# A change to a kernel

A Trainium2 kernel in raw Bass. Each change is traced through the code before it is run; then its result is given, and at the end why.

## The inputs

From the reference program:

~~~python
D_MODEL = 2048
BATCH = 1
SEQ = 256
DEPTH = 2
CHUNK = 64
EXPAND = 2
D_INNER = EXPAND * D_MODEL
HEAD_DIM = 128
N_HEADS = D_INNER // HEAD_DIM
N_LEFT_CHUNKS = 8
BAND = (N_LEFT_CHUNKS + 1) * CHUNK
REL_CLIP = 256
N_REL = 2 * REL_CLIP + 1
Q_BLOCK = 128
N_A_LAYERS = DEPTH // 2
N_B_LAYERS = DEPTH - N_A_LAYERS
EPS = 1e-6
NEG_INF = -1e30
N_META = 16
D_MIX = D_MODEL
CONV_W = D_MIX // 4
CONV_K = 31
HEAD_DIM_2 = 64
N_HEADS_2 = (D_MIX // 2) // HEAD_DIM_2
N_KV = 4
GROUP = N_HEADS_2 // N_KV
ATT_W = N_HEADS_2 * HEAD_DIM_2
KV_W = N_KV * HEAD_DIM_2
WINDOW = 128
BLOCK = 128
ROT_DIM = HEAD_DIM_2 // 4
ROPE_THETA = 500000.0
LRU_W = D_MIX // 4
LRU_HEADS = 8
LRU_HEAD_DIM = LRU_W // LRU_HEADS
LRU_CONV_K = 4
LRU_C = 8.0
IN_WIDTHS = (CONV_W, CONV_W, CONV_W,
             ATT_W, KV_W, KV_W, ATT_W,
             LRU_W, LRU_W)
IN_TOTAL = sum(IN_WIDTHS)
OUT_IN = CONV_W + ATT_W + LRU_W
LN_EPS = 1e-5
DEEPNORM_ALPHA = (2.0 * DEPTH) ** 0.25
NEG_INF_2 = -1e30
def setup_inputs(seed=0):
    out = dict(first_inputs(seed))
    for name, value in second_inputs(seed + 1).items():
        if name != "x":
            out[name + "_2"] = value
    return out
def setup_inputs(seed=0):
    import zlib
    import numpy as np
    out = dict(_drawn_inputs(seed))
    spreads = {}
    factors = {'a_norm': 8.0,
     'a_rel_bias': 8.0,
     'kv_norm': 8.0,
     'f_w': 2.912,
     'b_norm': 8.0,
     'final_norm': 2.888,
     'ln_in_g_2': 2.863,
     'conv_dw_b_2': 8.0,
     'conv_ln_g_2': 52.633,
     'conv_ln_b_2': 52.553,
     'conv_pw_b_2': 38.531,
     'attn_sinks_2': 48.367,
     'lru_conv_b_2': 8.0,
     'lru_ba_2': 200.0,
     'lru_bx_2': 64.0,
     'ln_in_b_2': 4.008}
    for name, (base, spread) in spreads.items():
        noise = np.random.default_rng([zlib.crc32(name.encode()), seed]).standard_normal(out[name].shape)
        drawn = base * np.exp(spread * noise) if base else spread * noise
        out[name] = __import__('jax').numpy.asarray(drawn.astype(out[name].dtype))
    for name, factor in factors.items():
        out[name] = (out[name] * factor).astype(out[name].dtype)
    return out
~~~

## The kernel

This version passes the check below. Parts that the changes do not touch are left out, as marked.

~~~python
from contextlib import ExitStack
import concourse.bass as bass
from concourse import mybir
import numpy as np
F32 = mybir.dt.float32
F32R = mybir.dt.float32r
ALU = mybir.AluOpType
ACT = mybir.ActivationFunctionType
AX_X = mybir.AxisListType.X
P = 128
D = 2048
KT = D // P
S = 256
META = 16
T = S + META
# ... lines 16 to 18 left out
UNIT_N = 256
PIECES = 4
PK = KT // PIECES
QKVG = 4
OUT_N = D // UNIT_N
# ... lines 24 to 29 left out
UNITS_ATT = QKVG * PAIRS
# ... lines 31 to 57 left out
def shape_constants():
# ... lines 59 to 69 left out
    meta = np.zeros((P, META), np.float32)
# ... lines 71 to 115 left out
        self.engine, self.sem, self.base, self.done = engine, sem, 0, 0
# ... lines 117 to 122 left out
VECTORS = ["a_norm", "b_norm", "kv_norm", "final_norm", "ln_in_g_2", "ln_in_b_2"]
def part_of(w, s, shape):
    return w[:, s, 0:1, :] if shape == "tile" else w[:, s, :, 0:P]
def build_program(nc, io, const_at):
    with ExitStack() as ctx:
        def sb(name, shape, dt=F32):
            return ctx.enter_context(nc.sbuf_tensor(name, shape, dt))
        def sem(name):
            return ctx.enter_context(nc.semaphore(name))
        w_raw = sb("w_raw", [P, PIECES, PK, UNIT_N])
        w_hi = sb("w_hi", [P, PIECES, PK, UNIT_N], F32R)
        w_lo = sb("w_lo", [P, PIECES, PK, UNIT_N], F32R)
        operand = sb("operand", [P, 4 * KT * T], F32R)
        x_res = sb("x_res", [P, KT, T])
        scratch = sb("scratch", [P, 17730])
        consts = sb("consts", [P, 2 * P])
        gains = sb("gains", [P, len(VECTORS) * KT])
        eps = sb("eps", [P, 2])
        proj = ctx.enter_context(nc.psum_tensor("proj", [P, 4, 512], F32))
        ps_s = ctx.enter_context(nc.psum_tensor("ps_s", [P, 2, 512], F32))
        ps_t = ctx.enter_context(nc.psum_tensor("ps_t", [P, 2, 512], F32))
        cum_dram = nc.dram_tensor("cumulative_log_forget", (HEADS, S), F32).ap()
        ident, ones = consts[:, 0:P], consts[:, P:2 * P]
        x1 = x_res[:, :, META:T]
# ... lines 147 to 152 left out
        q_t, k_t, v_t, g_t = qkvg
# ... lines 154 to 156 left out
        scores = one.take(2, 384)
        p_t = one.take(2, 384)
        v_tok = one.take(2, S)
# ... lines 160 to 162 left out
        rstd, rstd_column = norm_rstd[:, 0:S], norm_rstd[:, S:S + 2]
# ... lines 164 to 170 left out
        before = p_t.rearrange("p a b -> p (a b)")
# ... lines 172 to 222 left out
        ln_mu, ln_mean, ln_root, ln_rstd, ln_spare = (stats[:, n, :] for n in range(5))
        ln_sums = stats[:, 6:8, :]
        ln_sq = [stats[:, 8:12, :], stats[:, 12:16, :]]
        meta_in = scratch[0:META, 0:D]
# ... lines 227 to 231 left out
        pieces_split = sem("pieces_split")
        pieces_used = sem("pieces_used")
        half_copied = sem("half_copied")
        proj_free = sem("proj_free")
# ... lines 236 to 243 left out
        x_updated = sem("x_updated")
# ... lines 245 to 248 left out
        rstd_ready = sem("rstd_ready")
        scaled = sem("scaled")
# ... lines 251 to 269 left out
        exp_done = sem("exp_done")
        recip_ready = sem("recip_ready")
# ... lines 272 to 278 stand in the diff
        og_done = sem("og_done")
        og_hi = sem("og_hi")
        og_split = sem("og_split")
        dve_step = sem("dve_step")
        out_stored = sem("out_stored")
        meta_landed = sem("meta_landed")
# ... lines 285 to 290 stand in the diff
        rows_turned = sem("rows_turned")
        rows_copied = sem("rows_copied")
        ln_summable = sem("ln_summable")
        ln_summed = sem("ln_summed")
        ln_mu_ready = sem("ln_mu_ready")
        centred = sem("centred")
# ... lines 297 to 357 left out
        def gain(vector, k):
            column = VECTORS.index(vector) * KT + k
            return gains[:, column:column + 1]
# ... lines 361 to 363 left out
        def _(sp):
            def load_unit(unit, w, row0, column):
                for s in range(PIECES):
                    sp.wait_ge(pieces_split, unit * PIECES + s + 1)
                    rows = w[row0 + s * PK * P:row0 + (s + 1) * PK * P, :]
                    src = rows.rearrange("(k p) n -> p k n", p=P)[:, :, bass.ds(column, UNIT_N)]
                    sp.dma_start(w_raw[:, s], src).then_inc(raw_landed[s], 16)
# ... lines 371 to 375 left out
            def load_pair(phase, i, last):
                unit = UNIT0[phase] + QKVG * i
                n = pair0[phase] + i
                sp.wait_ge(bias_ready, n + 1)
# ... lines 380 to 384 left out
                sp.dma_start(bias_raw, src).then_inc(bias_landed, 16)
# ... lines 386 to 390 left out
            for phase in phases:
                if phase == "A":
                    load_unit(1, w_of[phase][1], 0, 0)
                else:
                    for c in (0, 1):
                        load_unit(UNIT0[phase] + c, w_of[phase][c], 0, 0)
                    sp.wait_ge(cum_copied, 1)
                    sp.dma_start(cum_dram, cum_row).then_inc(cum_stored, 16)
                    sp.wait_ge(cum_stored, 16)
# ... lines 400 to 402 left out
                with sp.Fori(0, OUT_N) as j:
                    for half in range(2):
                        load_unit(UNIT0[phase] + UNITS_ATT + 2 * j + half, w_out_of[phase], half * D, j * UNIT_N)
# ... lines 406 to 412 stand in the diff
                sp.dma_start(dst, io["shape_constants"][:, at:at + n]).then_inc(consts_2_in, 16)
            w_in = io["w_in_2"].rearrange("l d n -> (l d) n")
            w_out = io["w_out_2"].rearrange("l d n -> (l d) n")
            def load_rows(unit, w, row0, column, first=0):
                for s in range(PIECES):
                    sp.wait_ge(pieces_split, unit * PIECES + s + 1)
                    rows = w[bass.ds(row0 + (s + first) % PIECES * PK * P, PK * P), :]
                    src = rows.rearrange("(k p) n -> p k n", p=P)[:, :, bass.ds(column, UNIT_N)]
                    sp.dma_start(w_raw[:, s], src).then_inc(raw_landed[s], 16)
            with sp.Fori(0, DEPTH) as l:
                u0 = UNIT_2 + UNITS_2 * l
                sp.wait_ge(affine_act, 4 * l + 4)
                sp.wait_ge(affine_pool, 4 * l + 4)
# ... lines 426 to 441 left out
                for s in range(PIECES):
                    sp.wait_ge(pieces_split, (u0 + U_LRU) * PIECES + s + 1)
                    src = io["lru_blocks"][bass.ds(l, 1)].rearrange("a p t n -> p (a t) n")
                    sp.dma_start(w_raw[:, s, 0:1], src[:, s:s + 1, :]).then_inc(raw_landed[s], 16)
                load_columns(U_RGATE, COL["r_gate"], 2)
                for s in range(PIECES):
                    sp.wait_ge(pieces_split, (u0 + U_PW) * PIECES + s + 1)
                    src = io["conv_pw_w_2"][bass.ds(l, 1)].rearrange("a (k p) n -> p (a k) n", p=P)
                    sp.dma_start(w_raw[:, s, :, 0:P], src[:, :, s * P:(s + 1) * P]).then_inc(raw_landed[s], 16)
# ... lines 451 to 453 left out
            for c in range(4):
                for t in range(2):
                    sp.wait_ge(copied_out_dve if t == 0 else copied_out_act, c + 1)
                    sp.dma_start(io["out"][0, t * P:(t + 1) * P, c * 512:(c + 1) * 512],
                                 out_rows[:, t, c * 512:(c + 1) * 512]).then_inc(out_stored, 16)
            sp.wait_ge(out_stored, 16 * 8)
        @block.gpsimd
        def _(pool):
            pool.wait_ge(consts_in, 16 * 7)
            for phase in phases:
                if phase == "B":
                    pool.wait_ge(cum_copied, 1)
                with pool.Fori(0, PAIRS) as i:
# ... lines 467 to 470 left out
                    if phase == "B":
                        m = pool.tensor_copy(cum_pair, cum[:, :, bass.ds(2 * i, 2)]).then_inc(cum_picked, 1)
# ... lines 473 to 477 left out
                    else:
                        for t, cols, keys in ((0, slice(0, P), P), (1, slice(P, 384), S)):
                            m = pool.tensor_tensor(bias[:, :, cols], bias_raw[:, :, 0:keys],
                                                   cum_pair[:, t, :].unsqueeze(2).to_broadcast([P, 2, keys]), ALU.add)
                        m.then_inc(decay_ready, 1)
                        pool.wait_ge(decay_ready, i + 1)
# ... lines 484 to 497 stand in the diff
                    rows = slice(4 * c + 2, 4 * c + 4)
                    over_rows = [a[:, rows].unsqueeze(2).to_broadcast([P, 2, T]) for a in (g, b)]
                    pool.tensor_tensor(x_res[:, rows, :], x_res[:, rows, :], over_rows[0], ALU.mult).then_inc(affine_scaled, 1)
                    pool.wait_ge(affine_scaled, 4 * n + c + 1)
# ... lines 502 to 508 stand in the diff
                def divide_by_sums(i):
                    pool.wait_ge(recip_2_ready, PAIRS_2 * l + i + 1)
                    for rows, dst, part_sums, width in ((P, s2[:, :, 0:144], sums_2[:, 0, :], 144),
                                                        (P, s2[:, :, 146:418], sums_2[:, 1, :], T),
                                                        (META, sm[0:META, :, 0:META], sums_2[0:META, 2, :], META)):
# ... lines 514 to 517 left out
                pool.wait_ge(proj_free, OUTPUT_2 + OUTPUTS_2 * l + U_RX + 1 + 3)
# ... lines 519 to 532 left out
                pool.wait_ge(proj_free, OUTPUT_2 + OUTPUTS_2 * l + O_LRU + 3 + 3)
# ... lines 534 to 537 left out
        def _(act):
            act.sem_inc(s_added, 1)
            act.sem_inc(o_2_taken, 1)
            def split_hi(unit, s):
                piece = unit * PIECES + s
                act.wait_ge(raw_landed[s], 16 * unit + 16)
                act.wait_ge(pieces_used, piece + 1)
                act.activation(w_hi[:, s], w_raw[:, s], ACT.Copy).then_inc(hi_ready, 1)
            def copy_half(last_unit, output, bank):
# ... lines 547 to 552 stand in the diff
            def h_his(vector, dst, pairs):
                for pair_of_tiles in pairs:
                    for k in (2 * pair_of_tiles, 2 * pair_of_tiles + 1):
                        m = act.activation(dst[:, k, 0:S], x1[:, k, :], ACT.Identity, scale=gain(vector, k))
# ... lines 557 to 560 left out
            act.dma_start(vec_rows[0:len(VECTORS) * KT, :], io["norm_rows"]).then_inc(early_in, 16)
# ... lines 562 to 568 left out
            for j in range(KT // 2):
# ... lines 570 to 575 left out
                act.activation(squares, x1[:, 2 * j:2 * j + 2, :], ACT.Square).then_inc(squared, 1)
# ... lines 577 to 579 left out
            act.activation(fw_hi[:], fw, ACT.Copy).then_inc(fw_hi_ready, 1)
            def gated_hi(og0, c):
                act.wait_ge(og_done, og0 + 2 * c + 3)
                act.activation(gated[:, 4 * c:4 * c + 4, 0:S], og[:, 4 * c:4 * c + 4, :], ACT.Copy).then_inc(og_hi, 1)
            def pair(phase, i, last):
                n = pair0[phase] + i
                unit = UNIT0[phase] + QKVG * i
                output = OUTPUT0[phase] + QKVG * i
                for s in range(PIECES):
                    split_hi(unit + 2, s)
# ... lines 590 to 596 stand in the diff
                for h in range(2):
                    for t, (a, b) in enumerate(((0, P), (P, 384))):
                        act.activation(scores[:, h, a:b], scores[:, h, a:b], ACT.Exp, bias=row_max[:, t, h:h + 1],
# ... lines 600 to 603 left out
                    gated_hi(pair0[phase], 0)
                    gated_hi(pair0[phase], 1)
# ... lines 606 to 612 stand in the diff
                        split_hi(unit + 5, s)
                    copy_half(unit + 4, output + 4, 0)
            for phase in phases:
                r = phases.index(phase)
                if phase == "B":
                    h_his("b_norm", h_q, range(0, 4))
                root_of(r)
                if phase == "B":
                    h_his("b_norm", h_q, range(4, 8))
                    act.wait_ge(gate_exp_in, 1)
                    act.activation(gate_t, gate_u, ACT.Exp, scale=-1.0).then_inc(gate_exp, 1)
# ... lines 624 to 629 stand in the diff
                unit = UNIT0[phase] + UNITS_ATT
                og0 = pair0[phase]
# ... lines 632 to 635 left out
                def out_update(phase, j, bank, last=False):
                    unit = UNIT0[phase] + UNITS_ATT + 2 * j
                    output = OUTPUT0[phase] + UNITS_ATT + j
                    copy_half(unit + 1, output, bank)
                    act.wait_ge(x_updated, 8 * phases.index(phase) + j + 1)
                    if last and phase == "A":
                        h_his("kv_norm", h_kv, (7,))
                    act.activation(squares, x1[:, bass.ds(2 * j, 2), :], ACT.Square).then_inc(squared, 1)
# ... lines 644 to 656 left out
                if phase == "A":
                    act.wait_ge(pieces_used, PIECES * (u + 2))
                for s in range(PIECES):
                    if phase == "A":
                        h_his("kv_norm", h_kv, (2 * s, 2 * s + 1) if s < 3 else (6,))
# ... lines 662 to 670 stand in the diff
                        act.wait_ge(ln_sq_used, 4 * n + c - 1)
                    act.activation(ln_sq[c % 2], x_res[:, 4 * c:4 * c + 4, :], ACT.Square).then_inc(ln_squared, 1)
                act.wait_ge(ln_mean_ready, n + 1)
                act.activation(ln_root, ln_mean, ACT.Sqrt).then_inc(ln_root_ready, 1)
                def affine(c):
                    act.wait_ge(ln_scaled, 4 * n + c + 1)
                    for k in (4 * c, 4 * c + 1):
                        m = act.activation(x_res[:, k, :], x_res[:, k, :], ACT.Identity, scale=g[:, k:k + 1], bias=b[:, k:k + 1])
                    m.then_inc(affine_act, 1)
                affine(0)
                for c in range(4):
                    if c < 3:
                        affine(c + 1)
                    act.wait_ge(affine_act, 4 * n + c + 1)
# ... lines 685 to 691 stand in the diff
                act.activation(dst, proj[:, 2 * bank:2 * bank + 2, 0:T], ACT.Copy, scale=scale).then_inc(proj_free, 1)
            def hi_of(dst, src):
                act.activation(dst, src, ACT.Copy).then_inc(y_hi_ready, 1)
            with act.Fori(0, DEPTH) as l:
                u0 = UNIT_2 + UNITS_2 * l
                o0 = OUTPUT_2 + OUTPUTS_2 * l
                for j in range(4):
                    for s in range(PIECES):
                        split_hi(u0 + j + 1, s)
                    if j == 0:
                        act.wait_ge(exp_lam_in, l + 1)
                        act.activation(small[:, 1, :], small[:, 0, :], ACT.Exp, scale=-1.0).then_inc(exp_lam, 1)
                    copy_output(u0 + j, o0 + j, j % 2, slots[:, 2 * j:2 * j + 2, :], 0.5)
                act.wait_ge(proj_free, o0 + 4 + 2)
# ... lines 706 to 722 left out
                def split_part_hi(unit, s, shape):
                    act.wait_ge(raw_landed[s], 16 * unit + 16)
                    act.wait_ge(pieces_used, unit * PIECES + s + 1)
                    act.activation(part_of(w_hi, s, shape), part_of(w_raw, s, shape), ACT.Copy).then_inc(hi_ready, 1)
                def copy_turned(i):
                    act.wait_ge(turned_2, PAIRS_2 * l + i + 1)
                    act.activation(pt2, ps_t[:, :, 0:384], ACT.Copy).then_inc(pt2_ready, 1)
                def copy_head_outputs(i):
                    act.wait_ge(o_2_done, PAIRS_2 * l + i + 1)
                    act.activation(att[:, i, :], ps_t[:, 0, 0:T], ACT.Copy).then_inc(o_2_taken, 1)
                for i in range(PAIRS_2):
                    j = U_RX + i
                    u, o = u0 + j, o0 + j
                    if i == 7:
                        act.wait_ge(c_summed, l + 1)
                        act.wait_ge(rc_tap, 8 * l + 8)
                        act.activation(c_stat[:, 0, :], ps_s[:, 0, 0:T], ACT.Copy, scale=1.0 / CONV_D).then_inc(c_mu_ready, 1)
# ... lines 740 to 767 left out
                for t in range(CT):
                    split_hi(u0 + U_RGATE, t)
                    act.wait_ge(proj_free, o0 + O_LRU + t + 2)
                    bank = t % 2
# ... lines 772 to 805 left out
                for s in range(PIECES):
                    split_hi(u + 1, s)
                    act.wait_ge(proj_free, o + s + 2)
                    act.activation(conv[:, s, :], proj[:, 2 * (s % 2), 0:T], ACT.Identity,
                                   bias=vec[:, VEC["conv_pw_b"] + s:VEC["conv_pw_b"] + s + 1]).then_inc(proj_free, 1)
# ... lines 811 to 832 left out
        def _(pe):
            pe.sem_inc(pieces_used, PIECES)
            def multiply(unit, bank, rhs, first=True, last=True, chunk_wait=None):
                for s in range(PIECES):
                    pe.wait_ge(pieces_split, unit * PIECES + s + 1 + PIECES)
                    if chunk_wait is not None:
                        chunk_wait(s)
                    for kk in range(PK):
                        k = s * PK + kk
                        for t in range(2):
                            cols = slice(t * P, (t + 1) * P)
                            end = k == KT - 1
                            pe.matmul(proj[:, 2 * bank + t, :], w_hi[:, s, kk, cols], rhs[:, k, :],
                                      start=first and k == 0, stop=False)
# ... lines 847 to 852 stand in the diff
                pe.matmul(ps_t[:, 0, 0:S], ones, sumsq[:, 1, :], start=False, stop=True)
                for t in range(2):
                    for a in range(2):
                        m = pe.matmul(ps_t[:, 1, t:t + 1], sumsq[:, a, t * P:(t + 1) * P], ones[:, 0:1], start=a == 0, stop=a == 1)
                m.then_inc(norm_summed, 1)
            pe.wait_ge(early_in, 16 * 2)
            pe.transpose(ps_s[:, 0, 0:len(VECTORS) * KT], vec_rows[0:len(VECTORS) * KT, :],
                         ident[0:len(VECTORS) * KT, 0:len(VECTORS) * KT]).then_inc(vec_turned, 1)
# ... lines 861 to 871 left out
            def pair(phase, i, last):
                n = pair0[phase] + i
                unit = UNIT0[phase] + QKVG * i
                output = OUTPUT0[phase] + QKVG * i
                other = h_q if phase == "A" else h_kv
# ... lines 877 to 897 stand in the diff
                    multiply(unit + 4, 0, h_q)
# ... lines 899 to 905 stand in the diff
                m.then_inc(o_done, 1)
            def gates():
                pe.wait_ge(fw_split, 1)
                for k in range(KT):
                    if k % 2 == 0:
                        pe.wait_ge(h_split, KT // 2 + k // 2 + 1)
                    for t in range(2):
                        hi = h_kv[:, k, t * P:(t + 1) * P]
                        lo = h_kv[:, k, S + t * P:S + (t + 1) * P]
                        out = ps_s[:, t, 0:HEADS]
                        pe.matmul(out, hi, fw_hi[:, k, :], start=k == 0, stop=False)
# ... lines 917 to 922 stand in the diff
                pe.matmul(ps_s[:, 0, HEADS:2 * HEADS], ones, gate[:, 0, :], start=True, stop=False)
                pe.matmul(ps_s[:, 0, HEADS:2 * HEADS], tri, gate[:, 1, :], start=False, stop=True)
                pe.matmul(ps_s[0:HEADS, 1, 0:P], gate[:, 0, :], tri, start=True, stop=True)
                pe.matmul(ps_s[0:HEADS, 1, P:S], gate[:, 0, :], ones, start=True, stop=False)
                pe.matmul(ps_s[0:HEADS, 1, P:S], gate[:, 1, :], tri, start=False, stop=True).then_inc(cum_done, 1)
            for phase in phases:
# ... lines 929 to 934 left out
                pe.wait_ge(proj_free, OUTPUT0[phase] + 1)
# ... lines 936 to 940 left out
                multiply(UNIT0[phase], 0, h_q, chunk_wait=first_wait)
                if phase == "B":
                    running_sums()
# ... lines 944 to 950 stand in the diff
                        if s == 1:
# ... lines 952 to 979 stand in the diff
                pe.matmul(out, w_hi[:, s, kk, cols], lo, start=False, stop=False)
                return pe.matmul(out, w_lo[:, s, kk, cols], hi, start=False, stop=last)
            def multiply_piece(unit, bank, s, hi, lo, chunk_wait=None):
                pe.wait_ge(pieces_split, unit * PIECES + s + 1 + PIECES)
                if chunk_wait is not None:
# ... lines 985 to 989 left out
                m.then_inc(pieces_used, 1)
            def multiply_2(unit, output, bank, hi, lo, chunk_wait=None, after=()):
                pe.wait_ge(proj_free, output + 1)
                for s in range(PIECES):
                    multiply_piece(unit, bank, s, hi, lo, chunk_wait)
# ... lines 995 to 997 left out
            with pe.Fori(0, DEPTH) as l:
# ... lines 999 to 1011 left out
                def spread_keys(r):
                    pe.wait_ge(proj_free, o0 + U_K + 3)
# ... lines 1014 to 1020 left out
                def turn_values():
                    pe.wait_ge(k_spread_ready, KV_HEADS * l + 4)
                    pe.wait_ge(proj_free, o0 + U_V + 3)
# ... lines 1024 to 1028 left out
                def exchange_queries(r, banks):
                    pe.wait_ge(proj_free, o0 + U_Q + r + 3)
# ... lines 1031 to 1124 left out
            for c in range(4):
                pe.wait_ge(affine_act, 4 * DEPTH + c + 1)
                pe.wait_ge(affine_pool, 4 * DEPTH + c + 1)
                for t in range(2):
                    bank = (2 * c + t) % 4
# ... lines 1130 to 1136 left out
        def _(dve):
# ... lines 1138 to 1148 left out
            def take_scaled(output, bank, dst, scale=1.0):
                take_output(output, bank, dst)
                dve.wait_ge(proj_free, output + 3)
                dve.scalar_tensor_tensor(dst, dst, scale, rstd.unsqueeze(1).to_broadcast([P, 2, S]), ALU.mult, ALU.mult)\
                   .then_inc(scaled, 1)
# ... lines 1154 to 1161 left out
            def reciprocal_of_root(n):
                dve.wait_ge(root_ready, n + 1)
                step(dve.reciprocal(norm_rstd, norm_root))
                refine(norm_rstd, norm_mean, norm_spare).then_inc(rstd_ready, 1)
                dve.wait_ge(rstd_ready, n + 1)
            def h_los(first, vector, dst, pairs):
                for pair_of_tiles in pairs:
                    dve.wait_ge(h_hi, first + pair_of_tiles + 1)
# ... lines 1170 to 1179 left out
            dve.tensor_copy(gains[:], ps_s[:, 0, 0:len(VECTORS) * KT]).then_inc(vec_copied, 1)
# ... lines 1181 to 1198 left out
            def gated_lo(r, c):
                dve.wait_ge(og_hi, 8 * r + c + 1)
                chunk = slice(4 * c, 4 * c + 4)
# ... lines 1202 to 1204 left out
            dve.tensor_tensor(fw_lo[:], fw, fw_hi[:].bitcast(F32), ALU.subtract).then_inc(fw_split, 1)
            def pair(phase, i, last):
                n = pair0[phase] + i
                unit = UNIT0[phase] + QKVG * i
                output = OUTPUT0[phase] + QKVG * i
                for s in range(PIECES):
                    split_lo(unit + 2, s)
# ... lines 1212 to 1218 stand in the diff
                split_lo(unit + 4, 0)
                dve.wait_ge(s_added, n + 2)
                dve.tensor_reduce(row_max[:, 0, :], scores[:, :, 0:P], AX_X, ALU.max)
                dve.tensor_reduce(row_max[:, 1, :], scores[:, :, P:384], AX_X, ALU.max).then_inc(maxed, 1)
# ... lines 1223 to 1228 left out
                for h in range(2):
                    for t, (a, b) in enumerate(((0, P), (P, 384))):
                        m = dve.tensor_scalar(scores[:, h, a:b], scores[:, h, a:b], row_sum[:, t, h:h + 1], None, ALU.mult)
                m.then_inc(p_ready, 1)
                split_lo(unit + 4, 2)
                split_lo(unit + 4, 3)
                if last:
# ... lines 1236 to 1243 stand in the diff
                dve.scalar_tensor_tensor(tanh_g, tanh_g, 1.0, g_t, ALU.add, ALU.mult).then_inc(silu_ready, 1)
                if not last:
# ... lines 1246 to 1249 left out
            def gate_heads(n, head):
                dve.wait_ge(o_done, n + 1)
                dve.wait_ge(silu_ready, n + 1)
                dve.tensor_tensor(og[:, bass.ds(head, 2), :], ps_s[:, :, 0:S], tanh_g, ALU.mult).then_inc(og_done, 1)
# ... lines 1254 to 1271 left out
            def copy_sums():
                dve.wait_ge(cum_done, 1)
                dve.tensor_copy(cum, ps_s[:, 0, 0:2 * HEADS].rearrange("p (t h) -> p t h", t=2))
                dve.tensor_scalar(cum_row, ps_s[0:HEADS, 1, 0:S], -1.0, None, ALU.mult).then_inc(cum_copied, 1)
            for phase in phases:
# ... lines 1277 to 1303 left out
                def out_update(j, bank, last=False):
                    output = OUTPUT0[phase] + UNITS_ATT + j
                    take_output(output, bank, v_t)
# ... lines 1307 to 1316 stand in the diff
                        j = 2 * m + 1 + jj
                        u = unit + 2 * j
# ... lines 1319 to 1325 left out
                    split_lo(u + 1, s)
                for s in range(PIECES):
# ... lines 1328 to 1356 stand in the diff
                step(dve.reciprocal(ln_rstd, ln_root))
                step(refine(ln_rstd, ln_mean, ln_spare))
                def scale(c):
                    chunk = x_res[:, 4 * c:4 * c + 4, :]
                    dve.tensor_tensor(chunk, chunk, over(ln_rstd, 4), ALU.mult).then_inc(ln_scaled, 1)
                scale(0)
                scale(1)
                for c in range(4):
                    if c < 2:
                        scale(c + 2)
                    rows = slice(4 * c, 4 * c + 4)
# ... lines 1368 to 1374 stand in the diff
                dve.wait_ge(hi_ready, unit * PIECES + s + 1)
                dve.tensor_tensor(part_of(w_lo, s, shape), part_of(w_raw, s, shape), part_of(w_hi, s, shape).bitcast(F32),
                                  ALU.subtract).then_inc(pieces_split, 1)
            def lo_of(count, chunk, src):
# ... lines 1379 to 1386 left out
            with dve.Fori(0, DEPTH) as l:
# ... lines 1388 to 1565 left out
                def mixed(j, bank):
                    unit = u0 + U_OUT + j
                    output = o0 + O_OUT + j
# ... lines 1569 to 1616 left out
~~~

## The check

Each version is built for the chip and then run in the instruction-level simulator with its race detector on. The run must end, and the outputs must be finite and agree with the reference within bounds. A version can fail by a data race, a semaphore race, a deadlock, NaN or inf, wrong values, a read of memory that it has not written, or a refusal by the build. The simulator fills memory that was never written with NaN and refuses most reads of bytes that still belong to an earlier tile.

## Change 1, to the kernel above

~~~diff
--- before.py
+++ after.py
@@ -272,7 +272,6 @@
         p_ready = sem("p_ready")
         turned = sem("turned")
         pt_ready = sem("pt_ready")
-        v_tok_ready = sem("v_tok_ready")
         tanh_done = sem("tanh_done")
         silu_ready = sem("silu_ready")
         o_done = sem("o_done")
@@ -285,6 +284,9 @@
         meta_turned = sem("meta_turned")
         meta_copied = sem("meta_copied")
         final_scaled = sem("final_scaled")
+        gain_summed = sem("gain_summed")
+        ln_mu_raw = sem("ln_mu_raw")
+        final_chunk = sem("final_chunk")
         x_normed = sem("x_normed")
         consts_2_in = sem("consts_2_in")
         rows_landed = sem("rows_landed")
@@ -406,7 +408,8 @@
             sp.wait_ge(og_split, 16)
             sp.dma_start(meta_in, io["meta_tokens_2"]).then_inc(meta_landed, 16)
             load_unit(UNIT_2, io["w_in_2"][0], 0, COL["val"])
-            sp.wait_ge(x_normed, 2)
+            sp.wait_ge(x_normed, 1)
+            sp.wait_ge(final_scaled, 6)
             for dst, name in ((mask_2, "mask_2"), (cos, "cos"), (sin, "sin"), (perm, "perm"),
                               (spread.rearrange("p a b -> p (a b)"), "spread")):
                 at, n = const_at[name]
@@ -484,14 +487,13 @@
                         m = pool.tensor_tensor(bias, bias, mask.unsqueeze(1).to_broadcast([P, 2, 384]), ALU.add)
                     m.then_inc(bias_ready, 1)
             pool.wait_ge(rstd_ready, 3)
-            mine = range(2, KT, 3)
-            for k in mine:
-                m = pool.tensor_tensor(x1[:, k, :], x1[:, k, :], rstd, ALU.mult)
-            m.then_inc(final_scaled, 1)
-            pool.wait_ge(final_scaled, 1)
-            for k in mine:
-                m = pool.tensor_scalar(x1[:, k, :], x1[:, k, :], gain("final_norm", k), None, ALU.mult)
-            m.then_inc(x_normed, 1)
+            for c in (1, 2, 3):
+                k = 4 * c + 3
+                pool.tensor_tensor(x1[:, k, :], x1[:, k, :], rstd, ALU.mult).then_inc(final_scaled, 1)
+                pool.wait_ge(final_scaled, 2 * c - 1)
+                pool.tensor_tensor(x1[:, k, :], x1[:, k, :], gain("final_norm", k).to_broadcast([P, S]), ALU.mult)\
+                    .then_inc(final_scaled, 1)
+            pool.wait_ge(final_scaled, 6)
             def affine_half(n, g, b):
                 for c in range(4):
                     pool.wait_ge(ln_scaled, 4 * n + c + 1)
@@ -502,7 +504,7 @@
                     pool.tensor_tensor(x_res[:, rows, :], x_res[:, rows, :], over_rows[1], ALU.add).then_inc(affine_pool, 1)
             g, b = (gains[:, VECTORS.index(v) * KT:(VECTORS.index(v) + 1) * KT] for v in ("ln_in_g_2", "ln_in_b_2"))
             affine_half(0, g, b)
-            pool.wait_ge(x_normed, 2)
+            pool.wait_ge(x_normed, 1)
             pool.memset(r_pad[:, :, 0:3], 0.0)
             pool.memset(c_pad[:, :, 0:TAPS - 1], 0.0).then_inc(pads_ready, 1)
             with pool.Fori(0, DEPTH) as l:
@@ -547,6 +549,12 @@
                 act.wait_ge(pieces_used, PIECES * (last_unit + 2))
                 act.wait_ge(proj_free, output + 2)
                 act.activation(part, proj[:, 2 * bank:2 * bank + 2, S:512], ACT.Copy).then_inc(half_copied, 1)
+            def take_values(last_unit, output, bank):
+                act.wait_ge(pieces_used, PIECES * (last_unit + 2))
+                for t in range(2):
+                    act.activation(v_tok[:, :, t * P:(t + 1) * P],
+                                   proj[:, 2 * bank + t, 0:S].rearrange("p (h d) -> p h d", h=2), ACT.Copy,
+                                   scale=rstd_column[:, t:t + 1]).then_inc((half_copied, proj_free)[t], 1)
             def root_of(n):
                 act.wait_ge(mean_ready, n + 1)
                 act.activation(norm_root, norm_mean, ACT.Sqrt).then_inc(root_ready, 1)
@@ -590,7 +598,7 @@
                 copy_half(unit + 1, output + 1, 1)
                 for s in range(PIECES):
                     split_hi(unit + 3, s)
-                copy_half(unit + 2, output + 2, 0)
+                take_values(unit + 2, output + 2, 0)
                 split_hi(unit + 4, 0)
                 split_hi(unit + 4, 1)
                 act.wait_ge(negmax_ready, n + 1)
@@ -606,7 +614,7 @@
                 copy_half(unit + 3, output + 3, 1)
                 act.wait_ge(turned, n + 1)
                 act.activation(p_t, ps_t[:, :, 0:384], ACT.Copy).then_inc(pt_ready, 1)
-                act.wait_ge(scaled, QKVG * n + 4)
+                act.wait_ge(scaled, 3 * n + 3)
                 act.activation(tanh_g, g_t, ACT.Tanh).then_inc(tanh_done, 1)
                 if not last:
                     for s in range(PIECES):
@@ -624,6 +632,7 @@
                 for s in range(PIECES):
                     split_hi(UNIT0[phase] + 1, s)
                 copy_half(UNIT0[phase], OUTPUT0[phase], 0)
+                act.wait_ge(rstd_ready, r + 1)
                 with act.Fori(0, PAIRS - 1) as i:
                     pair(phase, i, False)
                 pair(phase, PAIRS - 1, True)
@@ -662,9 +671,12 @@
                     split_hi(u + 2, s)
                 out_update(phase, j, 1, last=True)
             root_of(2)
-            def layer_norm(n, g, b):
+            def layer_norm(n, g, b, first=False):
                 act.wait_ge(ln_summed, n + 1)
-                act.activation(ln_mu, ps_t[:, 0, 0:T], ACT.Copy, scale=1.0 / D).then_inc(ln_mu_ready, 1)
+                if first:
+                    act.activation(ln_mu, ps_s[:, 1, 0:T], ACT.Copy, scale=1.0 / D).then_inc(ln_mu_raw, 1)
+                else:
+                    act.activation(ln_mu, ps_t[:, 0, 0:T], ACT.Copy, scale=1.0 / D).then_inc(ln_mu_ready, 1)
                 for c in range(4):
                     act.wait_ge(centred, 4 * n + c + 1)
                     if c >= 2:
@@ -685,7 +697,7 @@
                     act.wait_ge(affine_pool, 4 * n + c + 1)
                     act.activation(in_hi[:, 4 * c:4 * c + 4, :], x_res[:, 4 * c:4 * c + 4, :], ACT.Copy).then_inc(in_hi_ready, 1)
             g, b = (gains[:, VECTORS.index(v) * KT:(VECTORS.index(v) + 1) * KT] for v in ("ln_in_g_2", "ln_in_b_2"))
-            layer_norm(0, g, b)
+            layer_norm(0, g, b, first=True)
             def copy_output(unit, output, bank, dst, scale=1.0):
                 act.wait_ge(pieces_used, PIECES * (unit + 2))
                 act.wait_ge(proj_free, output + 2)
@@ -847,6 +859,19 @@
                             m = pe.matmul(proj[:, 2 * bank + t, 0:S], w_lo[:, s, kk, cols], rhs[:, k, 0:S],
                                           start=False, stop=last and end)
                     m.then_inc(pieces_used, 1)
+            def multiply_values(unit, bank, operand_kv):
+                for s in range(PIECES):
+                    pe.wait_ge(pieces_split, unit * PIECES + s + 1 + PIECES)
+                    for kk in range(PK):
+                        k = s * PK + kk
+                        for t in range(2):
+                            out = proj[:, 2 * bank + t, 0:UNIT_N]
+                            hi = operand_kv[:, k, t * P:(t + 1) * P]
+                            lo = operand_kv[:, k, S + t * P:S + (t + 1) * P]
+                            pe.matmul(out, hi, w_hi[:, s, kk, :], start=k == 0, stop=False)
+                            pe.matmul(out, hi, w_lo[:, s, kk, :], start=False, stop=False)
+                            m = pe.matmul(out, lo, w_hi[:, s, kk, :], start=False, stop=k == KT - 1)
+                    m.then_inc(pieces_used, 1)
             def norm_sum(n, ready):
                 pe.wait_ge(sumsq_ready, ready)
                 pe.matmul(ps_t[:, 0, 0:S], ones, sumsq[:, 0, :], start=True, stop=False)
@@ -877,21 +902,18 @@
                 pe.wait_ge(proj_free, output + 2)
                 multiply(unit + 1, 1, other)
                 pe.wait_ge(proj_free, output + 3)
-                multiply(unit + 2, 0, other)
-                pe.wait_ge(scaled, QKVG * n + 2)
+                multiply_values(unit + 2, 0, other)
+                pe.wait_ge(scaled, 3 * n + 2)
                 pe.wait_ge(og_done, n + 1)
                 for h in range(2):
                     pe.matmul(ps_s[:, h, 0:P], q_t[:, h, 0:P], k_t[:, h, 0:P], start=True, stop=True)
                     m = pe.matmul(ps_s[:, h, P:384], q_t[:, h, P:S], k_t[:, h, :], start=True, stop=True)
                 m.then_inc(scores_done, 1)
                 multiply(unit + 3, 1, h_q)
-                pe.wait_ge(scaled, QKVG * n + 3)
                 pe.wait_ge(p_ready, n + 1)
                 for h in range(2):
                     for c in range(3):
-                        pe.transpose(ps_t[:, h, c * P:(c + 1) * P], scores[:, h, (0, P, 2 * P)[c]:(0, P, 2 * P)[c] + P], ident)
-                    for t in range(2):
-                        m = pe.transpose(ps_s[:, h, t * P:(t + 1) * P], v_t[:, h, t * P:(t + 1) * P], ident)
+                        m = pe.transpose(ps_t[:, h, c * P:(c + 1) * P], scores[:, h, (0, P, 2 * P)[c]:(0, P, 2 * P)[c] + P], ident)
                 m.then_inc(turned, 1)
                 if not last:
                     pe.wait_ge(proj_free, output + 5)
@@ -899,7 +921,6 @@
                     values(n)
             def values(n):
                 pe.wait_ge(pt_ready, n + 1)
-                pe.wait_ge(v_tok_ready, n + 1)
                 for h in range(2):
                     pe.matmul(ps_s[:, h, 0:S], v_tok[:, h, 0:P], p_t[:, h, 0:S], start=True, stop=False)
                     m = pe.matmul(ps_s[:, h, P:S], v_tok[:, h, P:S], p_t[:, h, S:384], start=False, stop=True)
@@ -917,6 +938,11 @@
                         pe.matmul(out, hi, fw_lo[:, k, :], start=False, stop=False)
                         m = pe.matmul(out, lo, fw_hi[:, k, :], start=False, stop=k == KT - 1)
                 m.then_inc(z_done, 1)
+            def turn_meta():
+                pe.wait_ge(meta_landed, 16)
+                for k in range(KT):
+                    m = pe.transpose(ps_s[:, 0, k * META:(k + 1) * META], meta_in[:, k * P:(k + 1) * P], ident[0:META, 0:META])
+                m.then_inc(meta_turned, 1)
             def running_sums():
                 pe.wait_ge(logf_ready, 1)
                 pe.matmul(ps_s[:, 0, 0:HEADS], tri, gate[:, 0, :], start=True, stop=True)
@@ -944,7 +970,7 @@
                 with pe.Fori(0, PAIRS - 1) as i:
                     pair(phase, i, False)
                 pair(phase, PAIRS - 1, True)
-                def halves(j, bank, peeled=False):
+                def halves(j, bank, peeled=False, meta=False):
                     unit = UNIT0[phase] + UNITS_ATT + 2 * j
                     pe.wait_ge(proj_free, OUTPUT0[phase] + UNITS_ATT + j + 1)
                     def first_wait(s):
@@ -952,28 +978,31 @@
                             values(pair0[phase] + PAIRS - 1)
                         pe.wait_ge(og_split, 8 * r + s + 1)
                     multiply(unit, bank, gated[:, 0:KT], last=False, chunk_wait=first_wait if peeled else None)
+                    if meta:
+                        turn_meta()
                     wait = (lambda s: pe.wait_ge(og_split, 8 * r + 4 + s + 1)) if peeled else None
                     multiply(unit + 1, bank, gated[:, KT:2 * KT], first=False, chunk_wait=wait)
                 halves(0, 0, peeled=True)
                 with pe.Fori(0, (OUT_N - 2) // 2) as m:
                     for jj in range(2):
                         halves(2 * m + 1 + jj, (1 + jj) % 2)
-                halves(OUT_N - 1, 1)
+                halves(OUT_N - 1, 1, meta=phase == "B")
             norm_sum(2, 24)
-            pe.wait_ge(meta_landed, 16)
-            for k in range(KT):
-                m = pe.transpose(ps_s[:, 0, k * META:(k + 1) * META], meta_in[:, k * P:(k + 1) * P], ident[0:META, 0:META])
-            m.then_inc(meta_turned, 1)
+            pe.wait_ge(ln_summable, 1)
+            pe.wait_ge(gain_summed, OUT_N + 1)
+            pe.matmul(ps_s[:, 1, 0:T], ones, ln_sums[:, 0, :], start=True, stop=False)
+            pe.matmul(ps_s[:, 1, 0:T], ones, ln_sums[:, 1, :], start=False, stop=True).then_inc(ln_summed, 1)
             def layer_norm_sums(n, summable):
-                pe.wait_ge(ln_summable, summable)
-                pe.matmul(ps_t[:, 0, 0:T], ones, ln_sums[:, 0, :], start=True, stop=False)
-                pe.matmul(ps_t[:, 0, 0:T], ones, ln_sums[:, 1, :], start=False, stop=True).then_inc(ln_summed, 1)
+                if summable is not None:
+                    pe.wait_ge(ln_summable, summable)
+                    pe.matmul(ps_t[:, 0, 0:T], ones, ln_sums[:, 0, :], start=True, stop=False)
+                    pe.matmul(ps_t[:, 0, 0:T], ones, ln_sums[:, 1, :], start=False, stop=True).then_inc(ln_summed, 1)
                 for c in range(4):
                     pe.wait_ge(ln_squared, 4 * n + c + 1)
                     for k in range(4):
                         m = pe.matmul(ps_t[:, 1, 0:T], ones, ln_sq[c % 2][:, k, :], start=c + k == 0, stop=c + k == 6)
                     m.then_inc(ln_sq_used, 1)
-            layer_norm_sums(0, 1)
+            layer_norm_sums(0, None)
             def products(bank, t, s, kk, cols, hi, lo, first, last):
                 out = proj[:, 2 * bank + t, 0:T]
                 pe.matmul(out, w_hi[:, s, kk, cols], hi, start=first, stop=False)
@@ -1212,7 +1241,6 @@
                 take_scaled(output + 1, 1, k_t)
                 for s in range(PIECES):
                     split_lo(unit + 3, s)
-                take_scaled(output + 2, 0, v_t)
                 dve.wait_ge(scores_done, n + 1)
                 dve.wait_ge(bias_ready, n + 2)
                 dve.tensor_tensor(scores, ps_s[:, :, 0:384], bias, ALU.add).then_inc(s_added, 1)
@@ -1236,8 +1264,6 @@
                     gated_lo(phases.index(phase), 0)
                     gated_lo(phases.index(phase), 1)
                 take_scaled(output + 3, 1, g_t, scale=0.5)
-                dve.wait_ge(turned, n + 1)
-                dve.tensor_copy(v_tok, ps_s[:, :, 0:S]).then_inc(v_tok_ready, 1)
                 if not last:
                     split_lo(unit + 5, 0)
                 dve.wait_ge(tanh_done, n + 1)
@@ -1307,10 +1333,21 @@
                     dve.wait_ge(proj_free, output + 3)
                     xs = x1[:, bass.ds(2 * j, 2), :]
                     dve.tensor_tensor(xs, xs, v_t, ALU.add).then_inc(x_updated, 1)
+                    if phase == "B":
+                        dve.wait_ge(x_updated, 8 * r + j + 1)
+                        dve.wait_ge(gain_summed, j + 1)
+                        for t in range(2):
+                            column = VECTORS.index("final_norm") * KT + 2 * j + t
+                            m = dve.scalar_tensor_tensor(ln_sums[:, t:t + 1, META:T], x1[:, bass.ds(2 * j + t, 1), :],
+                                                         gains[:, bass.ds(column, 1)], ln_sums[:, t:t + 1, META:T],
+                                                         ALU.mult, ALU.add)
+                        m.then_inc(gain_summed, 1)
                     if not last:
                         dve.wait_ge(squared, 8 * (r + 1) + j + 1)
                         dve.tensor_tensor(sumsq, sumsq, squares, ALU.add).then_inc(sumsq_ready, 1)
                 step(dve.memset(sumsq, 0.0))
+                if phase == "B":
+                    dve.memset(ln_sums, 0.0).then_inc(gain_summed, 1)
                 out_update(0, 0)
                 with dve.Fori(0, (OUT_N - 2) // 2) as m:
                     for jj in range(2):
@@ -1328,29 +1365,48 @@
                     if phase == "A":
                         h_los(KT // 2, "kv_norm", h_kv, (2 * s, 2 * s + 1) if s < 3 else (6,))
                     split_lo(u + 2, s)
+                if phase == "B":
+                    dve.wait_ge(meta_turned, 1)
+                    dve.tensor_copy(x_res[:, :, 0:META], ps_s[:, 0, 0:KT * META].rearrange("p (k m) -> p k m", m=META))\
+                       .then_inc(meta_copied, 1)
+                    dve.wait_ge(meta_copied, 1)
+                    dve.tensor_reduce(ln_sums[:, 0, 0:META], x_res[:, :, 0:META].rearrange("p k t -> p t k"), AX_X, ALU.add)\
+                       .then_inc(ln_summable, 1)
                 out_update(j, 1, last=True)
             dve.wait_ge(squared, 24)
             dve.tensor_tensor(sumsq, sumsq, squares, ALU.add).then_inc(sumsq_ready, 1)
             mean_squares(2)
             reciprocal_of_root(2)
-            for k in range(KT):
-                if k % 3 != 2:
-                    m = dve.scalar_tensor_tensor(x1[:, k, :], x1[:, k, :], gain("final_norm", k), rstd, ALU.mult, ALU.mult)
-            m.then_inc(x_normed, 1)
-            dve.wait_ge(meta_turned, 1)
-            dve.tensor_copy(x_res[:, :, 0:META], ps_s[:, 0, 0:KT * META].rearrange("p (k m) -> p k m", m=META))\
-               .then_inc(meta_copied, 1)
-            dve.wait_ge(meta_copied, 1)
-            dve.wait_ge(x_normed, 2)
-            dve.memset(ln_sums[:, 1, :], 0.0)
-            dve.tensor_reduce(ln_sums[:, 0, :], x_res.rearrange("p k t -> p t k"), AX_X, ALU.add).then_inc(ln_summable, 1)
             def over(row, n):
                 return row.unsqueeze(1).to_broadcast([P, n, T])
-            def layer_norm(n):
-                dve.wait_ge(ln_mu_ready, n + 1)
-                for c in range(4):
-                    chunk = x_res[:, 4 * c:4 * c + 4, :]
-                    dve.tensor_tensor(chunk, chunk, over(ln_mu, 4), ALU.subtract).then_inc(centred, 1)
+            def centre(c):
+                chunk = x_res[:, 4 * c:4 * c + 4, :]
+                dve.tensor_tensor(chunk, chunk, over(ln_mu, 4), ALU.subtract).then_inc(centred, 1)
+            def final_norm(c):
+                for k in range(4 * c, 4 * c + (3 if c else 4)):
+                    m = dve.scalar_tensor_tensor(x1[:, k, :], x1[:, k, :], gain("final_norm", k), rstd, ALU.mult, ALU.mult)
+                m.then_inc(final_chunk, 1)
+                if c == 3:
+                    dve.wait_ge(final_chunk, 4)
+                    dve.sem_inc(x_normed, 1)
+            def layer_norm(n, first=False):
+                if first:
+                    dve.wait_ge(ln_mu_raw, 1)
+                    dve.tensor_tensor(ln_mu[:, META:T], ln_mu[:, META:T], rstd, ALU.mult).then_inc(ln_mu_ready, 1)
+                    final_norm(0)
+                    final_norm(1)
+                    dve.wait_ge(ln_mu_ready, 1)
+                    for c in range(4):
+                        if c < 2:
+                            final_norm(c + 2)
+                        dve.wait_ge(final_chunk, c + 1)
+                        if c:
+                            dve.wait_ge(final_scaled, 2 * c)
+                        centre(c)
+                else:
+                    dve.wait_ge(ln_mu_ready, n + 1)
+                    for c in range(4):
+                        centre(c)
                 dve.wait_ge(ln_sq_used, 4 * n + 4)
                 dve.tensor_scalar(ln_mean, ps_t[:, 1, 0:T], 1.0 / D, LN_EPS, ALU.mult, ALU.add).then_inc(ln_mean_ready, 1)
                 dve.wait_ge(ln_root_ready, n + 1)
@@ -1368,7 +1424,7 @@
                     dve.wait_ge(in_hi_ready, 4 * n + c + 1)
                     dve.tensor_tensor(in_lo[:, rows, :], x_res[:, rows, :], in_hi[:, rows, :].bitcast(F32), ALU.subtract)\
                        .then_inc(in_split, 1)
-            layer_norm(0)
+            layer_norm(0, first=True)
             steps_before = step.base + step.done
             LAYER_STEPS = 52
             def split_part_lo(unit, s, shape):
~~~

### Trace

1. Hunks in order.
 - Semaphores: `v_tok_ready` goes; `gain_summed`, `ln_mu_raw` and `final_chunk` are added.
 - SP: the constants load waits `x_normed` 1 and `final_scaled` 6.
 - Pool: final norm now covers tiles 7, 11, 15, with two increments each.
 - ACT: `take_values` reads `proj` banks 0 and 1, writes `v_tok`, and increments `half_copied` then `proj_free`. The tanh wait is `3 * n + 3`. A `rstd_ready` wait is added. The first `ln_mu` comes from `ps_s[:, 1]`.
 - PE: `multiply_values` is added, the value transposes go, `turn_meta` moves between the last two half-multiplies, and the first sum goes to `ps_s` bank 1.
 - DVE: the v take and the `v_tok` copy go. Gain-weighted sums into `ln_sums`, an early meta copy and a chunked final norm are added.

2. Values product shapes. `pe.matmul(out, hi, w_hi[:, s, kk, :], ...)` has stationary [128,128 tokens] and moving [128,256], so the output is tokens × 256 in bank t. Three products match the old hi·hi, lo·hi, hi·lo. `start=k == 0` opens one group per bank, t=0 and t=1 being different banks. `take_values` splits 256 columns into h=2, d=128 and writes `v_tok[:, :, t*P:(t+1)*P]`, the layout `v_tok[:, h, 0:P]` expects. The per-token scale is `rstd_column[:, t:t+1]`, covered by `act.wait_ge(rstd_ready, r + 1)`. The values agree.

3. `scaled` count. Each pair now has q, k and g, so after k it is 3n+2 and after g 3n+3. For n=0 that gives 2 and 3, for n=1 it gives 5 and 6. Both rewritten waits match.

4. Does `v_tok` get overwritten while pair n-1 still reads it? ACT waits `pieces_used` through unit+2 of pair n, whose matmuls follow `values(n-1)` on PE. The Trainium skill states that matmuls complete in program order, so the reads are over. The write side is covered by `pt_ready`, incremented later on ACT, whose queue is strict FIFO.

5. `proj_free` levels. It starts two ahead: `take_scaled(output)` frees a bank and then waits for `output + 3`. For pair 0 with output 0: q freed gives 3, k freed 4, v freed 5, g freed 6. Formerly DVE made these in order. Now v's increment comes from ACT.
 The old `copy_half` had `act.wait_ge(proj_free, output + 2)`, which for v means waiting for 4, so k was already freed. `take_values` has only `act.wait_ge(pieces_used, PIECES * (last_unit + 2))`. Is v's increment still ordered after k's?

6. Ordering path into ACT's increment. PE runs `multiply_values(unit + 2, ...)` after `proj_free` output+3, which is q freed only, and after `pieces_split` for unit+2. DVE makes those splits before `take_scaled(output + 1, 1, k_t)`. ACT before `take_values` does `split_hi(unit + 3, s)`, waiting on `raw_landed` and `pieces_used`. SP's load of unit+3 waits `pieces_split` at (unit+3)·4+s+1; with the four-piece head start that is a piece of unit+2, again before the k take. ACT's own `copy_half(unit + 1, ...)` precedes DVE's k take, so it gives nothing in the reverse direction. No printed line puts the k take before v's increment.

7. Who can be fooled? In `take_scaled(output+1)`, DVE does `take_output`, then `dve.wait_ge(proj_free, output + 3)` with its own output index, so level 4 for pair 0. From 3, either DVE's own increment for k or ACT's for v reaches 4. If ACT's comes first, the scaling reads `k_t` before its add has completed. The skill says that a same-engine Vector read after write with no semaphore is stale, so this wait is the needed order. In practice the v product is 96 matmuls and DVE's add normally wins, but nothing enforces it. The body of `take_output` is left out; its increment follows from the counts. This is a semaphore race.

8. Do later waits suffer too? `copy_half(unit + 3)` waits output+5 and PE's unit+4 also waits output+5. Both need the two increments together, so they hold. `multiply(unit + 3, 1, h_q)` is behind `scaled` 3n+2. Only the level-4 wait is ambiguous, and it recurs in every pair.

9. `turn_meta`. SP issues the meta DMA after loading unit 15 of the output and before `UNIT_2`; loading unit 15 needs only unit 14's splits, so PE's `meta_landed` wait ends. DVE's `meta_turned` wait follows its splits for u+1 and u+2; the latter need unit 15's pieces used, after `turn_meta`, so no cycle appears. `ps_s` bank 0 was freed by the gated outputs.

10. Gain sums. The memset gives `gain_summed` 1, then eight trips reach 9 = `OUT_N + 1`. Trip j waits j+1, ordering each accumulation. Columns 0:META of row 1 stay zero from the memset, and row 0's are the meta reduction. Whether `stats` overlaps something live in phase B is in left-out lines.

11. Final norm. DVE takes 0–3, 4–6, 8–10, 12–14 and Pool takes 7, 11, 15. `centre(c)` waits `final_chunk` c+1 and `final_scaled` 2c, covering 2, 4, 6. SP waits for all readers before the constants land. `ln_mu_ready` goes to 1 by DVE and later by ACT in sequence.

12. Weighing: the arithmetic, counts and banks close, and the suspected cycle does not exist. The open point is `proj_free`, incremented by ACT and DVE with no order while DVE waits for the level either can supply. A detector that judges ordering rather than the luck of one run should report it in the first pair. The forecast is a semaphore race; a pass remains possible if only the met order counts.

Verdict before the run: it fails with a semaphore race (chance of passing: 36 in 100).

### Result

The version failed with a semaphore race.

~~~text
SemaphoreRace: Activation (I-1619) increments semaphore 108:proj_free from 4 to 5 and is not ordered after DVE (I-9999)'s wait for it >= 4, which can be met by DVE (I-9995) (incremented it to 4) and also by this update: on hardware the wait may pass after either.
~~~

## Trying a fix

Step 7 found this fault. In pair 0 the DVE wait for 108:proj_free >= 4 is the k take's, met by I-9995; Activation I-1619 is the t=1 copy in `take_values`. That increment needs an order after k's, which the dropped `output + 2` wait gave.

~~~diff
--- before.py
+++ after.py
@@ -552,4 +552,5 @@
             def take_values(last_unit, output, bank):
                 act.wait_ge(pieces_used, PIECES * (last_unit + 2))
+                act.wait_ge(proj_free, output + 2)
                 for t in range(2):
                     act.activation(v_tok[:, :, t * P:(t + 1) * P],
~~~

For the v output of pair 0 the wait is for 4, so ACT's increment to 5 follows every increment that DVE's wait counted. The k take needs only earlier ACT copies and splits, as before the change, so no cycle appears. The g increment follows ACT's later wait for 5. The remaining risk is a fault hidden behind the first one, most likely in the early `ln_sums` or the chunked norm, whose storage rests on left-out lines. Chance of passing: 72 in 100.

The patched version passed the check.

The pass confirms that the wait on `proj_free` ends the race and that neither a deadlock nor a second fault appears; the patched version was not run on a chip. The patch cures the fault. Both of ACT's value copies now wait until DVE has freed the k output, as the earlier `copy_half` for v did; only the t=1 copy, which increments `proj_free`, needs that order. That the g increment follows ACT's wait for 5 rests partly on the left-out `take_output`.

## Why change 1 failed

For a wait for at least a count, an increment that the wait did not count is safe when it is ordered after the wait, or after the increments that the wait counted. It races only when it is ordered after neither. The message names the first order; the passing run bears out the second. Before the change, DVE made the k and v increments in program order, with its wait between them.

On a chip, a wait passed early would let DVE read `k_t` before its add landed; the Trainium skill's VectorE page measures some such unsynchronised same-engine reads as stale. DVE's add probably wins that race, so harm is possible, but no run here shows it.

The trace in hindsight. The forecast was right, by the right cause. Steps 5 to 7 decided it, and their ordering argument holds. Step 7 put the stale read too generally: the Trainium skill measures it for some same-engine reads, not for every one. These recounts hold too: 96 matmuls (16 × 2 × 3), `scaled` 2 and 3 then 5 and 6, `gain_summed` 9, `final_scaled` 2, 4, 6.

Step 4 rested partly on ACT's strict FIFO: the copy that increments `pt_ready` comes after the `v_tok` copies on ACT. Steps 5 and 7 inferred the increment in the left-out `take_output` from counts; the message shows DVE making that increment. Step 10's doubt over a `stats` overlap rests on left-out lines; the patched version retains that code without a report.

To carry over. When one increment of a shared counting semaphore moves to another engine, check each wait that relied on the old engine's program order: the new increment must be ordered after every wait whose level it could meet early, or after the increments that such a wait counts.
